# A change to a kernel

A Trainium2 kernel in raw Bass. Each change is traced through the code before it is run; then its result is given, and at the end why.

## The inputs

From the reference program:

~~~python
D_MODEL = 2048
BATCH = 1
SEQ = 256
DEPTH = 1
GRID_W = 64
CTX_LEN = 256
HEAD_DIM = 128
N_Q_HEADS = 16
N_KV_HEADS = 4
Q_PER_KV = N_Q_HEADS // N_KV_HEADS
ATTN_WIDTH = N_Q_HEADS * HEAD_DIM
KV_WIDTH = N_KV_HEADS * HEAD_DIM
N_FOURIER_GROUPS = 4
FOURIER_GROUP_DIM = 256
FOURIER_WIDTH = N_FOURIER_GROUPS * FOURIER_GROUP_DIM
N_BRANCHES = 2
Q_END = ATTN_WIDTH
K_END = Q_END + KV_WIDTH
V_END = K_END + KV_WIDTH
F_END = V_END + FOURIER_WIDTH
IN_WIDTH = F_END + N_BRANCHES * D_MODEL
D_FF = 4 * D_MODEL
N_MOD = 6
Q_BLOCK = 128
ROPE_THETA = 10000.0
ROPE_AXIS_PAIRS = HEAD_DIM // 4
EPS = 1e-6
kernel_name = 'hybrid_gqa_fnet_adaln_prefix_block'
_drawn_inputs = setup_inputs
def setup_inputs(seed: int = 0) -> dict:
    key = jax.random.key(seed)
    ks = jax.random.split(key, 17)
    def nrm(k, shape, scale):
        return jax.random.normal(k, shape, dtype=jnp.float32) * scale
    return {
        'x': nrm(ks[0], (BATCH, SEQ, D_MODEL), 1.0),
        'c': nrm(ks[1], (BATCH, D_MODEL), 1.0),
        'ctx': nrm(ks[2], (BATCH, CTX_LEN, D_MODEL), 1.0),
        'c_ctx': nrm(ks[3], (D_MODEL,), 1.0),
        'w_ada': nrm(ks[4], (DEPTH, D_MODEL, N_MOD * D_MODEL), 0.5 * D_MODEL ** -0.5),
        'b_ada': nrm(ks[5], (DEPTH, N_MOD * D_MODEL), 0.02),
        'norm1_g': 1.0 + nrm(ks[6], (DEPTH, D_MODEL), 0.02),
        'w_in': nrm(ks[7], (DEPTH, D_MODEL, IN_WIDTH), D_MODEL ** -0.5),
        'q_norm_g': 1.0 + nrm(ks[8], (DEPTH, HEAD_DIM), 0.02),
        'k_norm_g': 1.0 + nrm(ks[9], (DEPTH, HEAD_DIM), 0.02),
        'w_attn_o': nrm(ks[10], (DEPTH, ATTN_WIDTH, D_MODEL), ATTN_WIDTH ** -0.5),
        'w_fourier': nrm(ks[11], (DEPTH, FOURIER_WIDTH, D_MODEL), FOURIER_WIDTH ** -0.5),
        'w_out': nrm(ks[12], (DEPTH, D_MODEL, D_MODEL), D_MODEL ** -0.5),
        'norm2_g': 1.0 + nrm(ks[13], (DEPTH, D_MODEL), 0.02),
        'w1': nrm(ks[14], (DEPTH, D_MODEL, D_FF), D_MODEL ** -0.5),
        'w2': nrm(ks[15], (DEPTH, D_FF, D_MODEL), D_FF ** -0.5),
        'final_norm_g': 1.0 + nrm(ks[16], (D_MODEL,), 0.02),
    }
def setup_inputs(seed=0):
    import zlib
    import numpy as np
    out = dict(_drawn_inputs(seed))
    spreads = {}
    factors = {'ctx': 6.324,
     'norm1_g': 8.0,
     'q_norm_g': 8.0,
     'k_norm_g': 8.0,
     'norm2_g': 5.904,
     'final_norm_g': 2.914}
    for name, (base, spread) in spreads.items():
        noise = np.random.default_rng([zlib.crc32(name.encode()), seed]).standard_normal(out[name].shape)
        drawn = base * np.exp(spread * noise) if base else spread * noise
        out[name] = jnp.asarray(drawn.astype(out[name].dtype))
    for name, factor in factors.items():
        out[name] = (out[name] * factor).astype(out[name].dtype)
    return out
~~~

## The kernel

This version passes the check below. Parts that the changes do not touch are left out, as marked.

~~~python
from contextlib import ExitStack
import numpy as np
import concourse.bass as bass
from concourse import mybir
F32 = mybir.dt.float32
F32R = mybir.dt.float32r
ALU = mybir.AluOpType
ACT = mybir.ActivationFunctionType
AX = mybir.AxisListType
P = 128
D = 2048
T = 256
TB = T // P
KT = D // P
# ... lines 15 to 18 left out
DFF = 4 * D
# ... lines 20 to 23 left out
NC = 1024
HC = 512
# ... lines 26 to 28 left out
RAW = 8
# ... lines 30 to 58 left out
N1 = DFF // NC
M2 = M1 + N1 * KT
# ... lines 61 to 81 left out
W2 = W1 + N1 * KT
# ... lines 83 to 135 left out
for _i in range(N1):
# ... lines 137 to 150 left out
KV_OUT = {min(FIRST[f"V{q}"], LAST[f"K{q}"] + 2): f"K{q}" for q in range(QUARTERS)}
KV_OUT |= {LAST[f"V{q}"] + (1 if q + 1 == QUARTERS else 2): f"V{q}" for q in range(QUARTERS)}
TAB_LOAD, TAB_K = FIRST["S2"] + 4, FIRST["C2"] + 2
MOD_COLS = {LAST[name] + (4 if name == "S0" else 0 if name == "C0" else 3 if name == "S1" else 1 if name[0] == "S" else 2 if name in ("C1", "C2") else 1): p for p, name in enumerate(MODS)}
MOD_ADD = {LAST[name] + (5 if name[0] == "S" else 2): p for p, name in enumerate(MODS) if name != "C0"}
XTR = {4 * i - 1 + 2 * j: [(v, 4 * (i % 2) + 2 * j), (v, 4 * (i % 2) + 2 * j + 1)]
       for i, v in enumerate("xxcc") for j in range(2)}
FOUR1 = {FIRST["Q0"] + 1 + 2 * d: d for d in range(4)}
FOUR2 = {FIRST["Q0"] + 9 + g: g for g in range(4)}
FOUR_LO = {FIRST["Q0"] + 10 + g: g for g in range(4)}
K_SQUARES = {LAST[f"K{QUARTERS - 1}"] + 1 + t: t for t in range(4)}
K_ROPE = {FIRST["F"] + (0, 2, 5, 8)[t]: t for t in range(4)}
KTR = {FIRST["F"] + 11 + t: (t, t + 1) for t in (0, 2)}
SQ_Q = {FIRST["Q0"] + 16 + g: (0, g) for g in range(4)} | {FIRST["Q1"] + 17 + 2 * g: (1, g) for g in range(4)}
ROPE_Q = {FIRST["Q0"] + 17 + g: (0, g) for g in range(4)} | {FIRST["Q1"] + 19 + 2 * g: (1, g) for g in range(4)}
QTR = {FIRST["Q0"] + 20 + g: (0, g) for g in range(4)} | {FIRST["Q1"] + 22 + 2 * g: (1, g) for g in range(4)}
LO_BEHIND = 2
UNITS = NH * TB
SLOT0 = FIRST["Q1"] + 8
SLOTS = {SLOT0 + 2 * u: u for u in range(UNITS + 3)}
OH = {SLOT0 + 2 * UNITS + 1 + g: g for g in range(4)}
OL = {SLOT0 + 2 * (UNITS + 2) + g: g for g in range(4)}
MTR = {FIRST["B0"] + 10 + g: [(0, g), (0, g + 1)] for g in (0, 2)} | {FIRST["O0"] + 1 + g: [(1, g), (1, g + 1)] for g in (0, 2)}
# ... lines 174 to 180 stand in the diff
for _c in range(2):
    for _p in range(NP):
        _seven = SEVEN_AT[_c].index(_p) + (0, SEVENS_TO[0])[_c] if _p in SEVEN_AT[_c] else None
        PAIRS.append((_c, _p, _seven, len(PLAIN)))
# ... lines 185 to 193 stand in the diff
H2_READY[0][0:2] = [1, 1]
G1_LOAD, G2_LOAD = FIRST["A0"] + 6, FIRST["A1"] + 4
X_LOAD = {FIRST["B1"] + 4 + 4 * i: i for i in range(4)}
ADA_SUM = {m + 1 + 2 * h: (jc, h) for m, jc in ADA_END.items() if jc < 4 for h in range(2)}
MISC = [("vec", 0)] + XTR[-1]
for _m in range(M1):
    if _m in MOD_COLS:
        MISC.append(("mod", MOD_COLS[_m]))
    if _m in XTR:
        MISC += XTR[_m]
    if _m in ADA_SUM:
        MISC.append(("ada", ADA_SUM[_m]))
    if _m in KTR:
        MISC += [("k", t) for t in KTR[_m]]
    if _m in FOUR1:
        MISC.append(("four1", FOUR1[_m]))
    if _m in FOUR2:
        MISC.append(("four2", FOUR2[_m]))
    if _m in QTR:
        MISC.append(("q", QTR[_m]))
    if _m in MTR:
        MISC += [("m", key) for key in MTR[_m]]
MISC += [("xs", g) for g in range(8)]
# ... lines 217 to 234 left out
def block_program(nc, x, c, ctx_, c_ctx, w_ada, b_ada, norm1_g, w_in, q_norm_g, k_norm_g,
                  w_attn_o, w_fourier, w_out, norm2_g, w1, w2, final_norm_g,
                  identity, dft, rope_c, rope_s, out):
    with ExitStack() as stack:
# ... lines 239 to 241 left out
        for region, size in [("raw", RAW * NC * 4 // 1024), ("wh", 16), ("wl", 16), ("acc", 8), ("h", 32), ("x", 16), ("c", 32),
# ... lines 243 to 246 left out
        def place(name, shape, dt, region, skip=0):
            return nc.alloc_sbuf_tensor_at(name, shape, dt, offset=where[region] + skip)
# ... lines 249 to 255 left out
        raw = place("raw", [P, RAW, NC], F32, "raw")
# ... lines 257 to 289 left out
        oT = place("oT", [P, NH, T], F32, "c")
        gateA = place("gateA", [P, TB, D], F32, "x")
        gateF = place("gateF", [P, TB, D], F32, "c", 16384)
        x1 = place("x1", [P, TB, D], F32, "kv")
        scr = place("scr", [P, 4, HC], F32, "f")
        junk_1 = place("junk_1", [P, 4, HC], F32, "f", 8192)
        xs = place("xs", [P, TB, D], F32, "x")
        hs = place("hs", [P, TB, NC], F32, "f")
        hmod2 = place("hmod2", [P, 2, 4, P], F32, "acc")
        moreH = place("moreH", [P, 2, NC], F32R, "q")
        moreL = place("moreL", [P, 2, NC], F32R, "q", 8192)
        hid = place("hid", [P, DFF // P, T], F32, "x")
        fsum = place("fsum", [P, 2, 4, T], F32, "f")
        g1row = place("g1row", [P, D], F32, "g1")
        dft_sb = place("dft_sb", [P, TB, 3 * FG], F32, "c")
        ropeC = place("ropeC", [P, TB, HD], F32, "g1", TB * 3 * FG * 4)
        ropeS = place("ropeS", [P, TB, HD], F32, "g1", TB * (3 * FG + HD) * 4)
        g2row = place("g2row", [P, D], F32, "p")
        fgrow = place("fgrow", [P, D], F32, "g1")
        lastH = place("lastH", [P, 4, NC], F32R, "c")
        lastL = place("lastL", [P, 4, NC], F32R, "c", 16384)
        tF = place("tF", [P, 2, HC], F32, "h", 4096)
        tH = place("tH", [P, 4, HC], F32R, "h", 8192)
        tL = place("tL", [P, 4, HC], F32R, "h", 16384)
        scr2 = place("scr2", [P, 4, HC], F32, "h", 24576)
        comb = place("comb", [P, 4, HC], F32, "h", 16384)
        tS = [place("tS0", [P, 2, HC], F32, "h"), place("tS1", [P, 2, HC], F32, "f", 4096)]
        aF = place("aF", [P, 4, P], F32, "f")
        junk_2 = place("junk_2", [P, HC], F32, "f", 2048)
        aH = place("aH", [P, 7, P], F32R, "acc")
        aL = place("aL", [P, 7, P], F32R, "acc", 7 * P * 4)
        res = place("res", [P, TB, D], F32, "x")
        ident = little("ident", [P, P])
        cols = little("cols", [P, P])
        th = little("th", [P, 2, KT])
        cc = little("cc", [P, KT, 2])
        mods = little("mods", [P, 2, KT, 2])
        modsum = little("modsum", [P, len(MODS), 4, 2])
        adasum = little("adasum", [P, 8, 4])
        gain1 = little("gain1", [P, KT, 2])
        mods2 = little("mods2", [P, 2, KT])
        gain2 = little("gain2", [P, KT])
        tabC = little("tabC", [P, TB, HD])
        tabS = little("tabS", [P, TB, HD])
        gq = little("gq", [P, 2, HD])
        ssx = little("ssx", [P, 4])
        ssk = little("ssk", [P, 16])
        ssq = little("ssq", [P, 2, 16])
        ss1 = little("ss1", [P, TB, 6])
        ss2 = little("ss2", [P, TB, 6])
        msum = little("msum", [P, 16])
        half_neg = little("half_neg", [P, 16])
        rsx = little("rsx", [P, 4])
# ... lines 343 to 376 left out
        def sem(name):
            return stack.enter_context(nc.semaphore(name))
# ... lines 379 to 383 left out
        raw_full = [sem(f"raw_full{i}") for i in range(RAW)]
# ... lines 385 to 406 left out
        gemm_done = sem("gemm_done")
        bank_full = sem("bank_full")
# ... lines 409 to 430 left out
        pt_ready = sem("pt_ready")
        pv_done = sem("pv_done")
        o_ready = sem("o_ready")
        ol_done = sem("ol_done")
        mid_done = sem("mid_done")
        x1_ready = sem("x1_ready")
        sq1_ready = sem("sq1_ready")
        xs_ready = sem("xs_ready")
        h2_tmp = sem("h2_tmp")
        h2_lo = sem("h2_lo")
        hT_full = sem("hT_full")
        hid_ready = sem("hid_ready")
        fsum_done = sem("fsum_done")
        fsum_ready = sem("fsum_ready")
        hs_hi = sem("hs_hi")
        hs_lo = sem("hs_lo")
        z_full = sem("z_full")
        z_free = sem("z_free")
        a_sum = sem("a_sum")
        a_hi = sem("a_hi")
        a_lo = sem("a_lo")
        t_hi = sem("t_hi")
        t_lo = sem("t_lo")
# ... lines 454 to 459 stand in the diff
        sq2_ready = sem("sq2_ready")
        mean1_ready = sem("mean1_ready")
        xs_rest = sem("xs_rest")
        mean_ready = sem("mean_ready")
        rs2_ready = sem("rs2_ready")
        pre_ready = sem("pre_ready")
        res_ready = [sem(f"res_ready{i}") for i in range(8)]
        block = stack.enter_context(nc.Block())
        def misc_wait_full(eng, key):
            b, n = MISC_AT[key]
            eng.wait_ge(misc_full[b], n + 1)
            return bank[b]
        def misc_wait_freed(eng, key):
            b, n = MISC_AT[key]
            eng.wait_ge(misc_free[b], n + 1)
        def wait_bank(eng, ci, last, b):
            if b < 3:
                eng.wait_ge(bank_full, 3 * ci + b + 1)
            else:
                eng.wait_ge(gemm_done, last + 1)
        @block.sync
        def _(sp):
            def slot_free(s):
                if s < RAW:
                    return
                kind, a, k = STREAM[s - RAW]
                if kind == "M" and TILES[a][0] in MODS:
                    sp.wait_ge(gemm_done, a + 1)
                elif kind == "M":
                    sp.wait_ge(wl_done, NTH[a] + 1)
                elif kind == "W":
                    sp.wait_ge(wl_done, W1 + a * KT + k + 1)
                else:
                    sp.wait_ge(mac_step, a * KT + k + 1)
# ... lines 494 to 509 left out
            for n in range(4):
                t, source = ((xt, x), (ct, ctx_))[n // 2]
                sp.dma_start(t[:, n % 2, :], source[n % 2 * P:(n % 2 + 1) * P, :]).then_inc(tokens_in[n], 16)
            for s, (kind, a, k) in enumerate(STREAM):
                if kind == "M" and a == G1_LOAD:
                    sp.wait_ge(row_zero, 1)
                    sp.dma_start(g1row[0:1, :], b_ada[2 * D:3 * D].rearrange("(p n) -> p n", p=1)).then_inc(g1_in, 16)
                if kind == "M" and a == G2_LOAD:
                    sp.wait_ge(row_zero, 2)
                    sp.dma_start(g2row[0:1, :], b_ada[5 * D:6 * D].rearrange("(p n) -> p n", p=1)).then_inc(g2_in, 16)
                if kind == "M" and a in X_LOAD:
                    n, t = divmod(X_LOAD[a], TB)
                    sp.wait_ge(gemm_done, LAST["A1"] + 1)
                    sp.dma_start(x1[:, t, n * NC:(n + 1) * NC], x[t * P:(t + 1) * P, n * NC:(n + 1) * NC]).then_inc(xr_in, 16)
                slot_free(s)
                if kind == "M":
                    src = tile_source(a)
                elif kind == "W" and a == 0:
                    src = w1[k * P:(k + 1) * P, 0:NC]
                elif kind == "W":
                    half, kk = divmod(k, KT // 2)
                    col = a * NC + half * HC
                    src = w1[kk * 2 * P:(kk + 1) * 2 * P, col:col + HC].rearrange("(t p) n -> p t n", p=P)
                else:
                    src = w_ada[k * P:(k + 1) * P, ADA_COLS[a] * NC:(ADA_COLS[a] + 1) * NC]
                dst = raw[:, s % RAW, :]
                if (kind == "M" and TILES[a][0] in TWO_BLOCKS) or (kind == "W" and a):
                    dst = dst.rearrange("p (t n) -> p t n", t=2)
                sp.dma_start(dst, src).then_inc(raw_full[s % RAW], 16)
            sp.wait_ge(x1_ready, 8)
            sp.dma_start(fgrow[:], final_norm_g.partition_broadcast(P)).then_inc(fg_in, 16)
            for n in range(N2):
# ... lines 542 to 553 stand in the diff
                    for j in range(2):
                        sp.dma_start(tS[s % 2][:, j, :], w2[2 * p * P:(2 * p + 1) * P, c * NC + HC:(c + 1) * NC]).then_inc(t_first[s % 2], 16)
            for i in STORES:
                n, half, t = PARTS[i]
                col = n * NC + half * HC
                sp.wait_ge(res_ready[i], 1)
                sp.dma_start(out[t * P:(t + 1) * P, col:col + HC], res[:, t, col:col + HC]).then_inc(stored, 16)
            sp.wait_ge(stored, 16 * 8)
        @block.gpsimd
        def _(pool):
            nc.gpsimd.memset(cc32[:], 0.0).then_inc(const_set, 1)
            nc.gpsimd.memset(half_neg[:], -0.5).then_inc(const_set, 1)
            nc.gpsimd.memset(ss1[:, :, 4:5], EPS).then_inc(const_set, 1)
            nc.gpsimd.memset(ss2[:, :, 4:5], EPS).then_inc(const_set, 1)
            pool.wait_ge(const_set, 4)
            steps = [0]
            def then(ins):
                steps[0] += 1
                ins.then_inc(pool_step, 1)
                pool.wait_ge(pool_step, steps[0])
            def rstd(result, total, mean, width, n):
                then(nc.gpsimd.tensor_scalar(mean, total, 1.0 / width, EPS, ALU.mult, ALU.add))
                return nc.gpsimd.tensor_tensor(result, mean, half_neg[:, 0:n], ALU.pow)
# ... lines 577 to 584 left out
            def zero_row(row):
                nc.gpsimd.memset(row[:], 0.0).then_inc(row_zero, 1)
            def sum_row(jc):
                row = (g1row, g2row)[jc // 2 - 2]
                pool.wait_ge(mac_step, ROW_AFTER.get(jc, 8 * KT))
                nc.gpsimd.partition_all_reduce(row[:, jc % 2 * NC:(jc % 2 + 1) * NC], acc[:, jc % 2, :], P, bass.bass_isa.ReduceOp.add)\
                    .then_inc(row_done, 1)
            for ch in range(2):
                pool.wait_ge(sqq_ready, 16 * (ch + 1))
                pool.wait_ge(rstd_ready, 2 + ch)
                then(rstd(rsq[:, ch, :], ssq[:, ch, :], msum[:], HD, 16))
                then(nc.gpsimd.tensor_scalar(qs[:, ch, :], rsq[:, ch, :], SCALE, None, ALU.mult))
                nc.gpsimd.tensor_scalar(nqs[:, ch, :], qs[:, ch, :], -1.0, None, ALU.mult).then_inc(rstd_ready, 1)
            pool.wait_ge(s_done, UNITS)
            zero_row(g1row)
            pool.wait_ge(pv_done, UNITS)
            zero_row(g2row)
            sum_row(4)
            sum_row(5)
            for t in range(TB):
                pool.wait_ge(mean1_ready, t + 1)
                pool.wait_ge(rstd_ready, 4 + t)
                nc.gpsimd.tensor_tensor(rs1[:, t:t + 1], ss1[:, t, 5:6], half_neg[:, 0:1], ALU.pow).then_inc(rstd_ready, 1)
# ... lines 608 to 618 stand in the diff
                if s:
                    pool.wait_ge(a_lo, 3 * s)
                then(nc.gpsimd.tensor_tensor(aF[:, 0, :], hid[:, k2, P:T], hid[:, k1, P:T], ALU.subtract))
                nc.gpsimd.tensor_tensor(aF[:, 2, :], hid[:, k1, 0:P], hid[:, k1, P:T], ALU.subtract)
                then(nc.gpsimd.tensor_tensor(aF[:, 1, :], aF[:, 0, :], hid[:, k1, 0:P], ALU.add))
                nc.gpsimd.tensor_tensor(aF[:, 3, :], hid[:, k2, 0:P], aF[:, 1, :], ALU.subtract).then_inc(a_sum, 1)
            for t in range(TB):
                pool.wait_ge(mean_ready, t + 1)
                nc.gpsimd.tensor_tensor(rs2[:, t:t + 1], ss2[:, t, 5:6], half_neg[:, 0:1], ALU.pow).then_inc(rs2_ready, 1)
        @block.scalar
        def _(act):
            act.dma_start(rows[0:16, :], c.rearrange("(r n) -> r n", n=P)).then_inc(vec_in, 16)
            act.dma_start(rows[16:32, :], c_ctx.rearrange("(r n) -> r n", n=P)).then_inc(vec_in, 16)
            act.dma_start(rows[32:48, :], norm1_g.rearrange("(r n) -> r n", n=P)).then_inc(vec_in, 16)
            act.dma_start(rows[48:64, :], norm2_g.rearrange("(r n) -> r n", n=P)).then_inc(vec_in, 16)
            act.dma_start(rows[64:96, :], b_ada[0:2 * D].rearrange("(r n) -> r n", n=P)).then_inc(vec_in, 16)
            act.dma_start(rows[96:128, :], b_ada[3 * D:5 * D].rearrange("(r n) -> r n", n=P)).then_inc(vec_in, 16)
            act.dma_start(ident[:], identity).then_inc(ident_in, 16)
            def token_squares(n):
                t = (xt, ct)[n // 2]
                act.wait_ge(tokens_in[n], 16)
                if n:
                    act.wait_ge(sqx_ready, n)
# ... lines 642 to 646 left out
            nc.scalar.activation(cols[:], b0[:, 0:P], ACT.Copy).then_inc(misc_free[MISC_AT["vec", 0][0]], 1)
# ... lines 648 to 652 left out
            def split_hi(slot_wait, s, slot, n_raw):
                act.wait_ge(raw_full[s % RAW], n_raw)
                if slot_wait is not None:
                    act.wait_ge(gemm_done, slot_wait)
                nc.scalar.activation(slot, raw[:, s % RAW, :], ACT.Copy).then_inc(wh_done, 1)
            def modulate_hi(k):
# ... lines 659 to 667 left out
                for vv, dst in enumerate((hT, cT)):
                    n = 2 * k + vv
                    act.wait_ge(h_tmp, 2 * n + 2)
                    nc.scalar.activation(dst[0][:, 2 * k:2 * k + 2, :], hmod[:, vv, :, :], ACT.Copy).then_inc(h_hi, 1)
# ... lines 672 to 687 left out
            def token_copies(m):
                for key in XTR.get(m, []):
                    if key[0] == "x":
                        b = misc_wait_full(act, key)
                        f = 2 * key[1]
                        nc.scalar.activation(xhT[:, f:f + 2, :].rearrange("p f t -> p (f t)"), b[:], ACT.Copy)\
                            .then_inc(misc_free[MISC_AT[key][0]], 1)
            def mod_row(name):
                p, m = MODS.index(name), LAST[name]
                act.wait_ge(gemm_done, m + 1)
                if p >= 2:
                    misc_wait_full(act, ("mod", p - 2))
                nc.scalar.activation(modrow[:, p % 2, :], bank[MOD_BANK[name[0]]][:], ACT.Copy)\
                    .then_inc(modrow_ready, 1)
            def post(m):
# ... lines 703 to 711 left out
                if m == FIRST["F"] + 2:
                    act.wait_ge(gemm_done, LAST[f"V{QUARTERS - 1}"] + 1)
# ... lines 714 to 722 left out
                for t in KTR.get(m, ()):
                    b = misc_wait_full(act, ("k", t))
                    nc.scalar.activation(kT[0][:, :, t * P:(t + 1) * P], b[:].rearrange("p (h t) -> p h t", h=NKV),
                                         ACT.Copy).then_inc(k_hi, 1)
                if m == LAST["F"]:
                    evacuate("F", ACT.Copy, cut(fin, 0))
                if m in FOUR1:
                    d = FOUR1[m]
                    b = misc_wait_full(act, ("four1", d))
                    nc.scalar.activation(ab[:, 2 * d:2 * d + 2, :], b[:].rearrange("p (d n) -> p d n", d=2), ACT.Copy)\
                        .then_inc(misc_free[MISC_AT["four1", d][0]], 1)
                if m in FOUR2:
# ... lines 735 to 739 left out
                    nc.scalar.activation(yf[:, g % 2, :, 0:NE], even, ACT.Copy).then_inc(ye_ready, 1)
                if m in FOUR_LO:
                    g = FOUR_LO[m]
                    act.wait_ge(yf_ready, g + 1)
                    nc.scalar.activation(yT[0][:, 2 * g:2 * g + 2, :], yf[:, g % 2, :, :], ACT.Copy).then_inc(hi_done, 1)
                for ch in range(2):
                    if ch == 0 and m == LAST["Q0"]:
                        evacuate("Q0", ACT.Copy, cut(qraw, 0))
# ... lines 748 to 756 left out
                if m in QTR:
                    ch, g = QTR[m]
                    b = misc_wait_full(act, ("q", (ch, g)))
                    nc.scalar.activation(qT0[:, 2 * ch + g % 2, :, g // 2 * P:(g // 2 + 1) * P],
                                         b[:].rearrange("p (h t) -> p h t", h=4), ACT.Copy).then_inc(q_hi, 1)
                if m + 1 in GATE_ENDS:
                    gate_out(m + 1, (0, 1))
                if m in SLOTS:
                    u = SLOTS[m]
                    if u < UNITS:
                        h, t = divmod(u, TB)
# ... lines 768 to 774 left out
                    if 2 <= u < UNITS + 2:
# ... lines 776 to 779 left out
                        nc.scalar.activation(probsT[:, w % 2, :, :].rearrange("p k q -> p (k q)"), bank[6][:], ACT.Copy)\
                            .then_inc(pt_ready, 1)
                    if 3 <= u:
                        w = u - 3
                        h, t = divmod(w, TB)
                        act.wait_ge(pv_done, w + 1)
                        nc.scalar.activation(oT[:, h, t * P:(t + 1) * P], bank[7][:, 0:P], ACT.Copy)\
                            .then_inc(o_ready, 1)
                if m + 1 == LAST["Q1"]:
                    act.wait_ge(qr_ready, 4)
                    evacuate("Q1", ACT.Copy, cut(qraw, 0))
                if m in GATE_ENDS:
                    gate_out(m, (2, 3))
                if m in OH:
# ... lines 794 to 796 left out
                    nc.scalar.activation(oS[0][:, 4 * g:4 * g + 4, :], oT[:, 4 * g:4 * g + 4, :], ACT.Copy)\
                        .then_inc(hi_done, 1)
                for ch, g in MTR.get(m, ()):
                    b = misc_wait_full(act, ("m", (ch, g)))
                    f = 8 * ch + 2 * g
                    nc.scalar.activation(mT[0][:, f:f + 2, :].rearrange("p f t -> p (f t)"), b[:], ACT.Copy, scale=0.5)\
# ... lines 803 to 814 left out
            def modulate2_hi(g):
                (t, q), cols_t = XS_KEYS[g], slice(XS_KEYS[g][0] * P, (XS_KEYS[g][0] + 1) * P)
                def high(j0, j1):
                    nc.scalar.activation(h2T[0][:, 4 * q + j0:4 * q + j1, cols_t], hmod2[:, g % 2, j0:j1, :], ACT.Copy)\
# ... lines 819 to 824 left out
            def rest_scaled(t):
                act.wait_ge(rstd_ready, 5 + t)
                nc.scalar.activation(xs[:, t, NC:D], x1[:, t, NC:D], ACT.Copy, scale=rs1[:, t:t + 1]).then_inc(xs_rest, 1)
            token_copies(-1)
            for m in range(M1):
                if m == C0_END + 1:
                    mod_row("C0")
                if m in KV_OUT and KV_OUT[m] in ("K0", "V0"):
                    name = KV_OUT[m]
                    misc_wait_freed(act, ({"K": "x", "V": "c"}[name[0]], 7))
                    evacuate(name, ACT.Copy, lambda b: {"K": kraw, "V": v}[name[0]][:, b, :])
                if m == TURN0:
                    act.wait_ge(ol_done, 4)
                for mm in SPLIT_AT.get(m, []):
                    s = STREAM_AT["M", mm]
                    split_hi(None if BEFORE[mm] is None else BEFORE[mm] + 1, s, hi_slot(mm), 16 * (s // RAW + 1))
# ... lines 841 to 844 left out
            def hi_1(i, k):
                s = W1_AT[i, k]
                split_hi(i * KT + (M1 + k - SPL + 1), s, wh[:, k % SPL, :], 16 * (s // RAW + 1))
            def hidden(g):
                act.wait_ge(hT_full, g + 1)
                nc.scalar.activation(hid[:, 2 * g:2 * g + 2, :], bank[4 + g][:].rearrange("p (f t) -> p f t", f=2),
                                     ACT.Square).then_inc(hid_ready, 1)
            def square_sum(i, half):
                act.wait_ge(fsum_ready, i * 2 + (half - 1))
                nc.scalar.activation(hid[:, bass.ds(i * 8 + 4 * half, 4), :], fsum[:, half, :, :], ACT.Square)\
                    .then_inc(hid_ready, 1)
            def hi_first(k):
                m, s = M1 + k, W1_AT[0, k]
                if BEFORE[m] is None:
                    act.wait_ge(gemm_done, LAST["A1"] + 1)
                split_hi(None if BEFORE[m] is None else BEFORE[m] + 1, s, hi_slot(m), 16 * (s // RAW + 1))
# ... lines 861 to 878 left out
                hi_first(k)
            for k in range(KT):
                hi_1(1, k)
                if 3 <= k < 7:
                    hidden(k - 3)
                if k == 11:
                    square_sum(1, 0)
            for i in range(2, N1):
                for k in range(KT):
                    hi_1(i, k)
                    if k == 3:
                        square_sum(i - 1, 1)
                    if k == 11:
                        square_sum(i, 0)
            def tile_hi(n, width=NC):
                s = S2 + n
                act.wait_ge(raw_full[s % RAW], 16 * (s // RAW + 1))
                act.wait_ge(gemm_done, M2 + n - SPL + 1)
                nc.scalar.activation(wh[:, n % SPL, 0:width], raw[:, s % RAW, 0:width], ACT.Copy).then_inc(wh_done, 1)
            def plain_hi(i, p, x):
                if x >= 2:
                    act.wait_ge(gemm_done, M2 + 2 * PLAIN[x - 2] + 2)
                nc.scalar.activation(hidS[0][:, x % 2, :, :], hid[:, 2 * p:2 * p + 2, :], ACT.Copy).then_inc(hs_hi, 1)
# ... lines 902 to 907 stand in the diff
                    act.wait_ge(gemm_done, M2 + 2 * SEVENS[s - 1] + 2)
                nc.scalar.activation(aH[:, 4:6, :], hid[:, 2 * p:2 * p + 2, 0:P], ACT.Copy).then_inc(a_hi, 1)
# ... lines 910 to 920 stand in the diff
                act.wait_ge(t_lo, 2 * SEVENS_TO[c])
                nc.scalar.activation(comb[:, 0, :], bank[seven_bank(c, 0)][:], ACT.Copy).then_inc(p1_copied, 1)
            def last_square(i):
                n, half, t = PARTS[i]
                act.wait_ge(x2_ready, i + 1)
                if i:
                    act.wait_ge(sq2_ready, i)
                nc.scalar.activation(junk_2[:], last_part(x1, i), ACT.Square, scale=D ** -0.5,
                                     accum_out=ss2[:, t, 2 * n + half:2 * n + half + 1]).then_inc(sq2_ready, 1)
            def last_scaled(i, n_pre):
                t = PARTS[i][2]
                act.wait_ge(pre_ready, n_pre)
                nc.scalar.activation(last_part(res, i), last_part(res, i), ACT.Copy, scale=rs2[:, t:t + 1]).then_inc(res_ready[i], 1)
            for i, (ps, p, s, x) in enumerate(PAIRS):
                if s is None:
                    plain_hi(i, p, x)
                else:
                    seven_hi(i, p, s)
                if i == 1:
                    square_sum(N1 - 1, 1)
                if p == SEVEN_AT[ps][-1] + 2:
                    copy_p1(ps)
                if ps == 1 and 6 <= p < 10:
# ... lines 944 to 957 left out
        def _(dve):
# ... lines 959 to 989 left out
            def mod_columns(p):
                quarter, kind = divmod(p, 2)
# ... lines 992 to 1018 left out
            def first_modulation():
# ... lines 1020 to 1032 left out
                for j in range(2):
                    half = slice(j * HC, (j + 1) * HC)
                    nc.vector.tensor_tensor(lo[:, half], raw[:, s % RAW, half], hi[:, half].bitcast(F32), ALU.subtract)\
# ... lines 1036 to 1048 left out
            def split_lo(n_wh, s, hi, lo):
                dve.wait_ge(wh_done, n_wh)
                nc.vector.tensor_tensor(lo, raw[:, s % RAW, :], hi.bitcast(F32), ALU.subtract)\
                    .then_inc(wl_done, 1)
            def mac(j):
                jc, k = divmod(j, KT)
                s = STREAM.index(("A", jc, k))
                dve.wait_ge(raw_full[s % RAW], 16 * (s // RAW + 1))
                if k == 0:
                    if jc == 0:
                        dve.wait_ge(gemm_done, MODS_END)
# ... lines 1060 to 1064 left out
                    if jc in ROW_SUMS:
                        dve.wait_ge((g1_in, g2_in)[jc // 2 - 2], 16)
                        row = (g1row, g2row)[jc // 2 - 2]
                        nc.vector.scalar_tensor_tensor(acc[:, jc % 2, :], raw[:, s % RAW, :], cc[:, k, 0:1],
# ... lines 1069 to 1071 left out
                    nc.vector.tensor_scalar(acc[:, jc % 2, :], raw[:, s % RAW, :], cc[:, k, 0:1], None, ALU.mult)\
                        .then_inc(mac_step, 1)
                else:
                    dve.wait_ge(mac_step, j)
                    nc.vector.scalar_tensor_tensor(acc[:, jc % 2, :], raw[:, s % RAW, :], cc[:, k, 0:1], acc[:, jc % 2, :],
# ... lines 1077 to 1093 left out
            def post(m):
# ... lines 1095 to 1146 left out
                if m in ROPE_Q:
                    ch, g = ROPE_Q[m]
                    t, half = divmod(g, 2)
# ... lines 1150 to 1154 left out
                if m in SLOTS:
                    u = SLOTS[m]
                    if u < UNITS:
                        h, t = divmod(u, TB)
# ... lines 1159 to 1296 left out
            def add_halves(i, half):
                if isinstance(i, int) and i == 1:
                    dve.wait_ge(hT_full, 4)
                else:
                    dve.wait_ge(hid_ready, i * 2 + (half + 1))
                for f in range(4):
                    if f < 3:
                        dve.wait_ge(bank_full, i * 6 + (3 * CI1 - 3 + 3 * half + f + 1))
                    else:
                        dve.wait_ge(gemm_done, i * KT + (M1 + 8 * half + 8))
# ... lines 1307 to 1347 left out
                    add_halves(1, 0)
            for i in range(2, N1):
                for k in range(KT):
                    lo_1(i, k)
                    if (i, k) in LATE_AT:
                        mac(LATE_AT[i, k])
                    if k == 1:
                        add_halves(i - 1, 1)
                    if k == 9:
                        add_halves(i, 0)
            def plain_lo(i, p, x):
                dve.wait_ge(hs_hi, x + 1)
                nc.vector.tensor_tensor(hidS[1][:, x % 2, :, :], hid[:, 2 * p:2 * p + 2, :],
                                        hidS[0][:, x % 2, :, :].bitcast(F32), ALU.subtract).then_inc(hs_lo, 1)
                following = PAIRS[i + 1][2] if i + 1 < len(PAIRS) else None
                for e in range(2):
                    n = 2 * i + e
                    split_lo(W2 + n + 1, S2 + n, wh[:, n % SPL, :], wl[:, n % SPL, :])
                if following is not None:
                    block_sums(i + 1, following)
            def block_sums(i, s):
                n2 = 2 * i + 1
                r2 = raw[:, (S2 + n2) % RAW, :]
# ... lines 1371 to 1377 stand in the diff
                n1, n2 = 2 * i, 2 * i + 1
                for j in range(2):
                    dve.wait_ge(t_hi, 2 * s + j + 1)
                    if j:
                        dve.wait_ge(t_sum, s + 1)
                    part = slice(2 * j, 2 * j + 2)
                    nc.vector.tensor_tensor(tL[:, part, :], (tS[s % 2], tF)[j][:], tH[:, part, :].bitcast(F32), ALU.subtract).then_inc(t_lo, 1)
                dve.wait_ge(a_hi, 3 * s + 2)
                for part, src in ((slice(4, 6), hid[:, 2 * p:2 * p + 2, 0:P]), (slice(6, 7), hid[:, 2 * p + 1:2 * p + 2, P:T])):
                    nc.vector.tensor_tensor(aL[:, part, :], src, aH[:, part, :].bitcast(F32), ALU.subtract).then_inc(a_lo, 1)
                dve.wait_ge(a_hi, 3 * s + 3)
                nc.vector.tensor_tensor(aL[:, 0:4, :], aF[:], aH[:, 0:4, :].bitcast(F32), ALU.subtract).then_inc(a_lo, 1)
                for n, width in ((n1, HC), (n2, NC)):
                    dve.wait_ge(wh_done, W2 + n + 1)
                    nc.vector.tensor_tensor(wl[:, n % SPL, 0:width], raw[:, (S2 + n) % RAW, 0:width],
                                            wh[:, n % SPL, 0:width].bitcast(F32), ALU.subtract).then_inc(wl_done, 1)
            def combine(c, step):
                if step == "first":
                    dve.wait_ge(p1_copied, c + 1)
                    then(nc.vector.tensor_tensor(comb[:, 1, :], comb[:, 0, :], bank[seven_bank(c, 1)][:], ALU.subtract))
                    then(nc.vector.tensor_tensor(comb[:, 2, :], comb[:, 1, :], bank[seven_bank(c, 2)][:], ALU.add))
                elif step == "second":
                    then(nc.vector.tensor_tensor(comb[:, 1, :], comb[:, 1, :], bank[seven_bank(c, 3)][:], ALU.add))
                    nc.vector.tensor_tensor(comb[:, 3, :], comb[:, 2, :], bank[seven_bank(c, 3)][:], ALU.add).then_inc(combined, 1)
# ... lines 1402 to 1432 left out
            for i, (ps, p, s, x) in enumerate(PAIRS):
# ... lines 1434 to 1437 left out
                if i == 0:
                    add_halves(N1 - 1, 1)
                for step in COMBINE_AT.get(p - SEVEN_AT[ps][-1], ()):
                    combine(ps, step)
                if ps == 1:
                    if p == 2:
                        dve.wait_ge(gemm_done, M2 + 2 * NP)
# ... lines 1445 to 1448 left out
                    if p in PRESCALED_AT:
                        dve.wait_ge(fg_in, 16)
                        dve.wait_ge(x2_ready, 4)
                        prescaled(PRESCALED_AT[p])
# ... lines 1453 to 1469 left out
        def _(pe):
# ... lines 1471 to 1477 left out
            def products(b, terms, start, stop):
                for j, (a_hi, a_lo, w_hi, w_lo) in enumerate(terms):
                    first, last = start and j == 0, stop and j == len(terms) - 1
                    nc.tensor.matmul(bank[b][:], a_hi, w_hi, start=first, stop=False)
# ... lines 1482 to 1484 left out
            def tile_products(a, k, slot, banks, start, stop, free=None):
                for n, b in enumerate(banks):
# ... lines 1487 to 1492 left out
                    if n == 3:
                        ins.then_inc(gemm_done, 1)
# ... lines 1495 to 1507 left out
            def hook(m):
# ... lines 1509 to 1554 left out
                if m in QTR:
                    ch, g = QTR[m]
                    t, half = divmod(g, 2)
# ... lines 1558 to 1563 left out
                if m in SLOTS:
# ... lines 1565 to 1572 left out
                    if u < UNITS:
                        h, t = divmod(u, TB)
# ... lines 1575 to 1591 left out
                    if 3 <= u:
                        w = u - 3
                        h, t = divmod(w, TB)
# ... lines 1595 to 1607 left out
            for m, (name, k) in enumerate(TILES):
# ... lines 1609 to 1614 left out
                if name in MODS:
# ... lines 1616 to 1619 left out
                    pe.wait_ge(raw_full[s % RAW], 16 * (s // RAW + 1))
                    for j in range(2):
                        kk = 2 * k + j
                        rows_k = slice(kk % GROUPS * P // GROUPS, (kk % GROUPS + 1) * P // GROUPS)
                        ins = nc.tensor.matmul(bank[MOD_BANK[name[0]]][rows_k, :], cc32[:, kk, :],
                                               raw[:, s % RAW, j * HC:(j + 1) * HC],
                                               start=(kk < GROUPS), stop=(kk >= KT - GROUPS))
                    ins.then_inc(gemm_done, 1)
                elif name in KV:
# ... lines 1629 to 1634 left out
                    for t in range(4):
# ... lines 1636 to 1651 left out
                        if t == 3:
                            ins.then_inc(gemm_done, 1)
                        elif last:
                            ins.then_inc(bank_full, 1)
                else:
# ... lines 1657 to 1662 left out
                    if name[0] == "O" and k % 2 == 0 and name == "O0":
                        misc_wait_freed(pe, ("m", divmod(k // 2, 4)))
# ... lines 1665 to 1682 left out
            for i, b in enumerate(ROWS_FIRST):
                for m in range(TURN0, M1):
# ... lines 1685 to 1688 left out
                    if i == 3:
                        ins.then_inc(gemm_done, 1)
# ... lines 1691 to 1696 left out
            for t in range(TB):
                for k in range(TURN):
# ... lines 1699 to 1705 left out
                    if t:
                        ins.then_inc(gemm_done, 1)
# ... lines 1708 to 1723 left out
            def feature_product(i, k):
                half, kk = divmod(k, KT // 2)
                slot = k % SPL
                pe.wait_ge(wl_done, i * KT + (W1 + k + 1))
                for j in range(2):
                    block = 2 * kk + j
                    cols_f = [slice(j * HC + f * P, j * HC + (f + 1) * P) for f in range(4)]
                    for f in range(4):
                        out = bank[4 * half + f]
                        if block == 0:
                            if not (isinstance(i, int) and i == 1):
                                pe.wait_ge(fsum_done, i * 8 + (4 * half + f - 15))
                            elif half:
                                pe.wait_ge(hid_ready, f + 1)
# ... lines 1738 to 1746 left out
                ins.then_inc(gemm_done, 1)
# ... lines 1748 to 1755 left out
            for i in range(2, N1):
                for k in range(KT):
                    feature_product(i, k)
            def plain_products(i, c, x):
                pe.wait_ge(hs_lo, x + 1)
                for e in range(2):
                    n = 2 * i + e
                    pe.wait_ge(wl_done, W2 + n + 1)
                    if i == 0 and e == 0:
                        pe.wait_ge(fsum_done, 8 * (N1 - 2) + 4)
                    if i == NP and e == 0:
                        pe.wait_ge(combined, 1)
                    for b in range(4):
                        half, t = divmod(b, 2)
                        w, cols_t = slice(half * HC, (half + 1) * HC), slice(t * P, (t + 1) * P)
                        ins = products(plain_bank(c, b), [(hidS[0][:, x % 2, e, cols_t], hidS[1][:, x % 2, e, cols_t],
                                                           wh[:, n % SPL, w], wl[:, n % SPL, w])],
                                       i % NP == 0 and e == 0, n == 2 * NP - 1)
                    ins.then_inc(gemm_done, 1)
            def seven_products(i, c, s):
                n1, n2 = 2 * i, 2 * i + 1
                first, last = i - c * NP == SEVEN_AT[c][0], i - c * NP == SEVEN_AT[c][-1]
                left, right = slice(0, HC), slice(HC, NC)
                def extra(b, a, w_hi, w_lo):
                    return products(seven_bank(c, b), [(aH[:, a, :], aL[:, a, :], w_hi, w_lo)], first, last)
                def direct(b, a, w_hi, w_lo):
                    return products(plain_bank(c, b), [(aH[:, a, :], aL[:, a, :], w_hi, w_lo)], False, False)
                if first and c == 0:
                    pe.wait_ge(fsum_done, 8 * (N1 - 2) + 8)
                elif first:
                    pe.wait_ge(z_free, 4)
                pe.wait_ge(t_lo, 2 * s + 2)
                pe.wait_ge(a_lo, 3 * s + 3)
                pe.wait_ge(wl_done, W2 + n1 + 1)
                extra(0, 4, wh[:, n1 % SPL, left], wl[:, n1 % SPL, left]).then_inc(gemm_done, 1)
# ... lines 1791 to 1797 stand in the diff
            for i, (ps, p, s, x) in enumerate(PAIRS[:TAIL]):
                if s is None:
                    plain_products(i, ps, x)
                else:
                    seven_products(i, ps, s)
            def last_products(b, j):
                n, x = 2 * TAIL + j, PAIRS[TAIL + j // 2][3]
                half, t = divmod(b, 2)
                w, cols_t = slice(half * HC, (half + 1) * HC), slice(t * P, (t + 1) * P)
                return products(plain_bank(1, b), [(hidS[0][:, x % 2, j % 2, cols_t], hidS[1][:, x % 2, j % 2, cols_t],
                                     wh[:, n % SPL, w], wl[:, n % SPL, w])], False, j == 3)
            for j in range(4):
                if j % 2 == 0:
                    pe.wait_ge(hs_lo, PAIRS[TAIL + j // 2][3] + 1)
                pe.wait_ge(wl_done, W2 + 2 * TAIL + j + 1)
                for b in (0, 2):
                    ins = last_products(b, j)
                    if j == 3:
                        ins.then_inc(z_full, 1)
            for b in (1, 3):
                for j in range(4):
                    ins = last_products(b, j)
                ins.then_inc(z_full, 1)
def constants():
# ... lines 1822 to 1837 left out
INPUTS = ["x", "c", "ctx", "c_ctx", "w_ada", "b_ada", "norm1_g", "w_in", "q_norm_g", "k_norm_g", "w_attn_o",
          "w_fourier", "w_out", "norm2_g", "w1", "w2", "final_norm_g"]
# ... lines 1840 to 1856 left out
~~~

## The check

Each version is built for the chip and then run in the instruction-level simulator with its race detector on. The run must end, and the outputs must be finite and agree with the reference within bounds. A version can fail by a data race, a semaphore race, a deadlock, NaN or inf, wrong values, a read of memory that it has not written, or a refusal by the build. The simulator fills memory that was never written with NaN and refuses most reads of bytes that still belong to an earlier tile.

## Change 1, to the kernel above

~~~diff
--- before.py
+++ after.py
@@ -174,7 +174,7 @@
 ROWS_FIRST = (0, 2, 1, 3)
 PARTS = [(0, 0, 0), (0, 0, 1), (0, 1, 0), (0, 1, 1), (1, 0, 0), (1, 1, 0), (1, 0, 1), (1, 1, 1)]
 STORES = (0, 2, 4, 5, 1, 7, 6)
-SEVEN_AT = ((3, 6, 9, 12, 15, 18, 21, 24), (5, 8, 11, 14, 17, 20, 23))
+SEVEN_AT = ((4, 6, 9, 11, 14, 16, 19, 21, 23, 25), (5, 7, 10, 12, 14, 17, 19, 21, 23, 25))
 SEVENS_TO = (len(SEVEN_AT[0]), len(SEVEN_AT[0]) + len(SEVEN_AT[1]))
 NP = DFF // P // 2
 PAIRS, PLAIN = [], []
@@ -185,9 +185,9 @@
         if _seven is None:
             PLAIN.append(len(PAIRS) - 1)
 SEVENS = [i for i, pair in enumerate(PAIRS) if pair[2] is not None]
-COMBINE_AT = {3: ("first", "second"), 4: (0,), 5: (1,), 6: (2,), 7: (3,)}
+COMBINE_AT = {2: ("first", "second"), 3: (0,), 4: (1,), 5: (2, 3)}
 TAKEN_AT = {2: (0, 1), 3: (2, 3)}
-PRESCALED_AT = {6: 0, 9: 1, 12: 2, 15: 3}
+PRESCALED_AT = {6: 0, 8: 1, 9: 2, 11: 3}
 TAIL = 2 * NP - 2
 XS_KEYS = [(0, 0), (0, 1), (1, 0), (1, 1), (0, 2), (1, 2), (0, 3), (1, 3)]
 H2_READY = {t: [2 + XS_KEYS.index((t, k // 4)) for k in range(KT)] for t in range(TB)}
@@ -454,6 +454,8 @@
         p1_copied = sem("p1_copied")
         combined = sem("combined")
         t_sum = sem("t_sum")
+        t_used = sem("t_used")
+        t_start = sem("t_start")
         t_first = [sem(f"t_first{j}") for j in range(2)]
         t_acc = [sem(f"t_acc{j}") for j in range(2)]
         x2_ready = sem("x2_ready")
@@ -542,12 +544,12 @@
                 col, k = divmod(n, DFF // P)
                 sp.wait_ge(wl_done, W2 + n - RAW + 1)
                 sp.dma_start(raw[:, (S2 + n) % RAW, :], w2[k * P:(k + 1) * P, col * NC:(col + 1) * NC]).then_inc(raw_full[(S2 + n) % RAW], 16)
-                i, e = divmod(n - RAW + 7, 2)
-                if e == 0 and i in SEVENS:
+                if n % 2 == 0 and n // 2 + 1 in SEVENS[1:]:
+                    i = n // 2 + 1
                     s = SEVENS.index(i)
                     c, p = divmod(i, NP)
-                    if s == 0:
-                        sp.wait_ge(gemm_done, M2)
+                    if s == 1:
+                        sp.wait_ge(hid_ready, 4 + 2 * (N1 - 1))
                     if s >= 2:
                         sp.wait_ge(t_lo, 2 * s - 2)
                         sp.wait_ge(t_sum, s - 1)
@@ -608,11 +610,18 @@
             pool.wait_ge(h2_lo, 9)
             sum_row(6)
             sum_row(7)
+            pool.wait_ge(gemm_done, M2)
+            p = SEVENS[0]
+            for j in range(2):
+                nc.gpsimd.dma_start(tS[0][:, j, :], w2[2 * p * P:(2 * p + 1) * P, HC:NC]).then_inc(t_start, 16)
             pool.wait_ge(hid_ready, 4 + 2 * (N1 - 1))
             for i in SEVENS:
                 _, p, s, _ = PAIRS[i]
                 k1, k2 = 2 * p, 2 * p + 1
-                pool.wait_ge(t_first[s % 2], 32 * (s // 2 + 1))
+                if s == 0:
+                    pool.wait_ge(t_start, 32)
+                else:
+                    pool.wait_ge(t_first[s % 2], 32 * (s // 2 + s % 2))
                 row, col = 2 * p * P, i // NP * NC
                 nc.gpsimd.dma_start(tS[s % 2][:, 0, :], w2[row:row + P, col:col + HC], accum_op=ALU.add).then_inc(t_acc[s % 2], 16)
                 nc.gpsimd.dma_start(tS[s % 2][:, 1, :], w2[row + P:row + 2 * P, col + HC:col + NC], accum_op=ALU.add).then_inc(t_acc[s % 2], 16)
@@ -902,6 +911,13 @@
                 tile_hi(2 * i)
                 tile_hi(2 * i + 1)
             def seven_hi(i, p, s):
+                if s:
+                    act.wait_ge(t_used, s)
+                act.wait_ge(t_acc[s % 2], 32 * (s // 2 + 1))
+                nc.scalar.activation(tH[:, 0:2, :], tS[s % 2][:], ACT.Copy).then_inc(t_hi, 1)
+                act.wait_ge(t_sum, s + 1)
+                nc.scalar.activation(tH[:, 2:4, :], tF[:], ACT.Copy).then_inc(t_hi, 1)
+                tile_hi(2 * i, HC)
                 if s == 0:
                     act.wait_ge(row_done, 4)
                 else:
@@ -910,11 +926,6 @@
                 nc.scalar.activation(aH[:, 6, :], hid[:, 2 * p + 1, P:T], ACT.Copy).then_inc(a_hi, 1)
                 act.wait_ge(a_sum, s + 1)
                 nc.scalar.activation(aH[:, 0:4, :], aF[:], ACT.Copy).then_inc(a_hi, 1)
-                act.wait_ge(t_acc[s % 2], 32 * (s // 2 + 1))
-                nc.scalar.activation(tH[:, 0:2, :], tS[s % 2][:], ACT.Copy).then_inc(t_hi, 1)
-                act.wait_ge(t_sum, s + 1)
-                nc.scalar.activation(tH[:, 2:4, :], tF[:], ACT.Copy).then_inc(t_hi, 1)
-                tile_hi(2 * i, HC)
                 tile_hi(2 * i + 1)
             def copy_p1(c):
                 act.wait_ge(gemm_done, M2 + 2 * SEVENS[SEVENS_TO[c] - 1] + 2)
@@ -1371,7 +1382,7 @@
                 dve.wait_ge(raw_full[(S2 + n2) % RAW], 16 * ((S2 + n2) // RAW + 1))
                 dve.wait_ge(t_acc[s % 2], 32 * (s // 2 + 1))
                 if s:
-                    dve.wait_ge(t_hi, 2 * s)
+                    dve.wait_ge(t_lo, 2 * s)
                 then(nc.vector.tensor_tensor(tF[:, 0, :], tS[s % 2][:, 0, :], r2[:, HC:NC], ALU.add))
                 nc.vector.tensor_tensor(tF[:, 1, :], tF[:, 0, :], r2[:, 0:HC], ALU.add).then_inc(t_sum, 1)
             def seven_lo(i, p, s):
@@ -1791,7 +1802,7 @@
                 extra(2, 0, tH[:, 0, :], tL[:, 0, :])
                 extra(3, 2, tH[:, 1, :], tL[:, 1, :])
                 extra(1, 1, tH[:, 2, :], tL[:, 2, :])
-                direct(1, 6, tH[:, 3, :], tL[:, 3, :])
+                direct(1, 6, tH[:, 3, :], tL[:, 3, :]).then_inc(t_used, 1)
                 pe.wait_ge(wl_done, W2 + n2 + 1)
                 direct(0, 5, wh[:, n2 % SPL, left], wl[:, n2 % SPL, left])
                 direct(2, 3, wh[:, n2 % SPL, right], wl[:, n2 % SPL, right]).then_inc(gemm_done, 1)
~~~

### Trace

1. The hunks in order.
 - `SEVEN_AT` grows to 10 entries per column. `SEVENS_TO` becomes (10, 20).
 - `COMBINE_AT` and `PRESCALED_AT` move some DVE work earlier.
 - Two semaphores are added, `t_used` and `t_start`.
 - The sync loop issues the `tS` loads at n = 2i-2, for `SEVENS[1:]` only.
 - Pool loads `tS[0]` for s=0 itself. The `t_first` target becomes `32 * (s // 2 + s % 2)`.
 - In `seven_hi` the tH copies and `tile_hi(2 * i, HC)` go ahead of the aH copies, behind `t_used`.
 - `block_sums` waits on `t_lo` instead of `t_hi`.
 - The fourth tH matmul increments `t_used`.

2. Pair list. NP = 8192/128/2 = 32. SEVENS = 4, 6, 9, 11, 14, 16, 19, 21, 23, 25, then 37, 39, 42, 44, 46, 49, 51, 53, 55, 57. No two are adjacent, so each is preceded by a plain pair, whose `plain_lo` calls `block_sums`. TAIL = 62, and pairs 62 and 63 are plain. Both pair kinds raise `gemm_done` by 2, so targets such as `M2 + 2 * SEVENS[s - 1] + 2` still count correctly.

3. `t_first` counts. s=0 no longer adds to it. s=1 gives t_first[1]=32, target 32*(0+1)=32. s=2 gives t_first[0]=32, target 32. s=3: 64 and 32*(1+1)=64. s=18 is the ninth even load: 288, target 32*9. s=19 is the tenth odd load: 320, target 32*(9+1). `t_start` receives 2*16=32. Sync and Pool never share one of these semaphores. `t_acc` still gets 32 per use, s=0 included.

4. s=0 source and bytes. Pool copies rows of block 2*4, columns `HC:NC`, the same slice the sync formula gives for c=0. tS0 occupies h bytes 0..4096. Could PE still be reading the earlier contents of h? `pool.wait_ge(gemm_done, M2)` is the same guard sync had. The accumulating DMAs follow `wait_ge(t_start, 32)`, so each DMA has fully landed first, as the Trainium skill on DMA demands for an accumulate. Accumulation stays on the gpsimd queue.

5. s=1 and the f region. tS1 is at f 4096..8192, the bytes of fsum half 1. The ACT square of that half is the last `hid_ready` increment, and sync waits for `4 + 2 * (N1 - 1)` at n=10. Can that block for ever? DVE runs `add_halves(N1 - 1, 1)` at pair 0 and ACT squares at pair 1. Tiles 0..10 are already issued by then, and the loads so far suffice. It closes.

6. Reuse of tS. For s>=2, sync waits `t_lo >= 2s-2` and `t_sum >= s-1`. For s=2 these are 2 and 1: both lows of s=0 and its block sum. The first low waited on the ACT copy of tS0 through `t_hi`, so all readers are finished. Progress: for pair 9 (s=2), sync stops at n=16 until pair 4 (tiles 8, 9) is split. Those tiles are already issued. For the last, i=57, n=112 waits on s=17 at pair 53, tiles 106 and 107, also issued.

7. tH after the reorder. ACT at s no longer waits for all of seven s-1 before writing tH. PE reads tH in `extra(2..)`, `extra(3..)`, `extra(1..)` and `direct(1, 6, ...)`, and the last raises `t_used`. Are the earlier ones complete? The Trainium skill on TensorE states that MATMULs complete in program order. The two later directs use wh and wl, not tH. DVE's reads of tH are behind PE's `t_lo` wait. tL is rewritten only after `t_hi`, hence after `t_used`. For s=0 the tH bytes are protected by the chain gemm_done M2, t_start, t_acc.

8. tF. `block_sums` for s waits `t_lo >= 2s`, meaning both lows of s-1, the second of which reads tF. That low waited `t_hi >= 2s`, the ACT read of tF. The new wait includes the old one. It sits in the plain pair after seven s-1, so it is already due.

9. Cycle test in `seven_hi`. ACT waits `t_sum >= s+1`, which comes from the previous pair's `plain_lo`, needing earlier wh tiles, raw tile 2i+1, `t_acc`, and earlier `hs_hi` and `t_lo` counts. Sync issues tile 2i+1 once tile 2i-7 is split. Pool reaches the accumulate for s after `a_lo >= 3(s-1)`, which is seven s-2. Nothing points forward. DVE's order (t_hi, t_hi, a_hi, wh_done) agrees with the new ACT order, except that ACT raises the first wh_done before a_hi.

10. Gap of 2 and the wh ring. With 16 KiB and 4 KiB tiles SPL is 4. Pair 6's `tile_hi(12, HC)` waits M2+9, raised by pair 4's `extra(0, 4, ...)`, PE's only reader of slot n1=8. `tile_hi(13)` waits M2+10, the end of pair 4. Clean. The aH copies keep their wait for the end of seven s-1, and `row_done >= 4` at s=0 still precedes writing acc's bytes.

11. Combine. comb and tL are both at h 16384. `copy_p1` at p=27 waits for the end of pair 25's products and `t_lo` 20 (40 for c=1), so tL is free. DVE's first combine is now also at p=27 and waits `p1_copied >= c+1`. ACT reaches that copy after `plain_hi(27)`, which needs gemm results of pair 25 at most. Steps 0 to 3 end at p=30, before tL is written again at pair 37. PE's `combined >= 1` at pair 32 is met at p=27. The bodies of the numeric combine steps are left out.

12. Prescaled parts. If they go to `res` for n=0, the bytes are those of hid blocks 0-1, 8-9, 2-3 and 10-11, that is pairs 0, 4, 1 and 5. In column 1 they run at p=6, 8, 9, 11, after each of those pairs. Pair 5's Pool reads precede `a_sum`, which DVE has followed through `a_hi`. The body is left out, but part 3 at p=11 lies past pair 5. PE's `z_free` wait is still at pair 37, its place before.

13. Values. Each seven performs the same algebra over a different pair. `first` and `last` come from `SEVEN_AT`, so bank starts and stops follow. Twenty such pairs instead of fifteen raise rounding slightly, with hi/lo splits kept. No new operand is on an illegal memory.

14. Weighing. No printed line leaves an unordered access, a wrong count or a cycle. The riskiest new access is ACT writing tH for seven s while PE may still be inside seven s-1. It is closed by `act.wait_ge(t_used, s)` against the increment on the last tH matmul. What remains is the unprinted combine and prescale bodies and the tolerance. The forecast is that the version passes.

Verdict before the run: it passes the check (chance of passing: 85 in 100).

### Result

The version passed the check. It also gave the right result on a Trainium2 chip.

## Why change 1 passed

A near version failed with a data race:

~~~text
RaceCondition: Single-core race (core 0)
WRITE(fsum_101) without proper synchronization with prior op WRITE(tS0_115) that updates t_first0 to 16, but this WRITE only waited on t_first0 >= 0. The prior op is SDMA packets on HWDGE queue of SP (qSPDynamicHW) engines 0,1,2,3,4,5,6,7,8,9,10,11,12,13,14,15 (#544 on engine 0).
Prior Instruction I-1232 :  SP DMACopy out=[dt.float32@tS0_115_set:[[1024, 128], [1, 512]]] in=[dt.float32@in_w2_set+1573376:[[2048, 128], [1, 512]]] queue=qSPDynamicHW mode=Copy oob_is_err=True cce_op=AluOpType.bypass single_packet=False ant_dge_precooked=True  update:S[t_first0]+=16
[cut]
~~~

From that version to this one (the hunks that bear on the fault; 3 others are left out):

~~~diff
--- before.py
+++ after.py
@@ -314,5 +314,5 @@
         scr2 = place("scr2", [P, 4, HC], F32, "h", 24576)
         comb = place("comb", [P, 4, HC], F32, "h", 16384)
-        tS = [place("tS0", [P, 2, HC], F32, "f", 4096), place("tS1", [P, 2, HC], F32, "h")]
+        tS = [place("tS0", [P, 2, HC], F32, "h"), place("tS1", [P, 2, HC], F32, "f", 4096)]
         aF = place("aF", [P, 4, P], F32, "f")
         junk_2 = place("junk_2", [P, HC], F32, "f", 2048)
@@ -544,10 +545,10 @@
                 sp.wait_ge(wl_done, W2 + n - RAW + 1)
                 sp.dma_start(raw[:, (S2 + n) % RAW, :], w2[k * P:(k + 1) * P, col * NC:(col + 1) * NC]).then_inc(raw_full[(S2 + n) % RAW], 16)
-                if n % 2 == 0 and n // 2 + 1 in SEVENS:
+                if n % 2 == 0 and n // 2 + 1 in SEVENS[1:]:
                     i = n // 2 + 1
                     s = SEVENS.index(i)
                     c, p = divmod(i, NP)
                     if s == 1:
-                        sp.wait_ge(gemm_done, M2)
+                        sp.wait_ge(hid_ready, 4 + 2 * (N1 - 1))
                     if s >= 2:
                         sp.wait_ge(t_lo, 2 * s - 2)
@@ -610,9 +611,16 @@
             sum_row(6)
             sum_row(7)
+            pool.wait_ge(gemm_done, M2)
+            p = SEVENS[0]
+            for j in range(2):
+                nc.gpsimd.dma_start(tS[0][:, j, :], w2[2 * p * P:(2 * p + 1) * P, HC:NC]).then_inc(t_start, 16)
             pool.wait_ge(hid_ready, 4 + 2 * (N1 - 1))
             for i in SEVENS:
                 _, p, s, _ = PAIRS[i]
                 k1, k2 = 2 * p, 2 * p + 1
-                pool.wait_ge(t_first[s % 2], 32 * (s // 2 + 1))
+                if s == 0:
+                    pool.wait_ge(t_start, 32)
+                else:
+                    pool.wait_ge(t_first[s % 2], 32 * (s // 2 + s % 2))
                 row, col = 2 * p * P, i // NP * NC
                 nc.gpsimd.dma_start(tS[s % 2][:, 0, :], w2[row:row + P, col:col + HC], accum_op=ALU.add).then_inc(t_acc[s % 2], 16)
~~~

The easiest place to break is the reuse of region `f`, where `fsum` half 1 and one `tS` buffer share bytes from 4096. Here that buffer is `tS1`. Sync loads it first for pair 6, at `n` = 10, after `sp.wait_ge(hid_ready, 4 + 2 * (N1 - 1))`. The last of those increments is the square at pair 1 that reads `fsum[:, 1]`, and it follows the DVE sums that write it. `tS0` lies in `h` and is loaded by Pool after `pool.wait_ge(gemm_done, M2)`.

The near version had the placements swapped. Its s = 0 load went into `f` with no wait that covers `fsum`, since the extra waits stood only under `s == 1`, which was `gemm_done`, and under `s >= 2`. The message fits: source offset 1573376 = 768 * 2048 + 512, row block 6 of pair 3, the first seven, with `t_first0` at 16. The racing write to `fsum` waited on `t_first0 >= 0`. It is likely the one in `add_halves(N1 - 1, 1)`, as the message gives the tensor but not the call. The swap, the `hid_ready` wait and the Pool load together prevent this.

The rule comes from the code and the message: a DMA into aliased bytes needs a wait that covers the old tensor's last writes and reads by other engines.

The trace in hindsight. The forecast was right. Step 5 decided it: it placed `tS1` over `fsum` half 1 and closed it with `hid_ready`. Step 4 closed the `h` side with `gemm_done`. The recount agrees with the steps, for example source block 8 for pair 4, `n` = 10 and `n` = 112, and `t_first` of 288 and 320. Steps 11 and 12 left the numeric combine and prescale bodies open, and step 13 left the rounding open; the pass settles these for the simulator, and the right result on the chip does so there. Step 14 named the `tH` reuse as the riskiest access, while the near run failed at the one in step 5.

To carry over. When a prefetch is moved earlier into bytes aliased with an older buffer, check that the first load of each slot waits for the last write and read of the tensor under that particular slot, and recheck this when slots swap regions.
